# Two-layer model with gated linear attention, recurrent mixing and squared-ReLU MLPs

A Trainium2 kernel in raw Bass, and a series of changes to it. Each change is traced through the code, then its result is given.

The kernel runs two layers over 512 tokens, each made of a norm, a mixing part, an output projection and a squared-ReLU MLP, and it ends with a final norm. Weights arrive in chunks through two `w_raw` slots; ScalarE copies a high part into `w_hi`, GpSimd subtracts to obtain `w_lo`, and PE forms each product tile from three matmuls per block of 128 rows. Product tiles are numbered by `FIRST_TILE` and alternate between PSUM banks 0 and 1, while other products and the norm sums use banks 2 to 7. ScalarE and VectorE read the tiles, and the counts `gemm_done` (tile finished) and `gemm_evac0`/`gemm_evac1` (bank released) order PE against its readers. All other ordering between engines and DMAs is written by hand with semaphores.

## The inputs

The reference program's inputs, by name, type and shape:

~~~text
x: float32 [1, 512, 1024]
norm_mix: float32 [2, 1024]
norm_ffn: float32 [2, 1024]
w_up: float32 [2, 1024, 4096]
w_down: float32 [2, 4096, 1024]
norm_final: float32 [1024]
even_w_in: float32 [1, 1024, 2576]
even_w_out: float32 [1, 1024, 1024]
gla_w_alpha2: float32 [1, 16, 256]
gla_b_alpha: float32 [1, 256]
gla_norm: float32 [1, 512]
sgu_ln_g: float32 [1, 512]
sgu_ln_b: float32 [1, 512]
sgu_w: float32 [1, 4, 128, 128]
sgu_b: float32 [1, 4, 128]
odd_w_in: float32 [1, 1024, 2720]
odd_w_out: float32 [1, 1024, 1024]
rwkv_mu: float32 [1, 1696]
rwkv_w0: float32 [1, 512]
rwkv_w2: float32 [1, 32, 512]
rwkv_a0: float32 [1, 512]
rwkv_a2: float32 [1, 32, 512]
rwkv_g2: float32 [1, 96, 512]
rwkv_k_k: float32 [1, 512]
rwkv_k_a: float32 [1, 512]
rwkv_r_k: float32 [1, 8, 64]
rwkv_gn_g: float32 [1, 512]
rwkv_gn_b: float32 [1, 512]
conv_w: float32 [1, 31, 512]
conv_b: float32 [1, 512]
conv_ln_g: float32 [1, 512]
conv_ln_b: float32 [1, 512]
~~~

## The kernel

This version passes the check below. Parts that the changes do not touch are left out, as marked.

~~~python
import concourse.bass as bass
from concourse import mybir
from contextlib import ExitStack
import numpy as np
D = 1024
SEQ = 512
FF = 4 * D
P = 128
KD = D // P
TT = SEQ // P
GLA_CHUNK = 64
RW_CHUNK = 128
TAPS = 31
CT = 4
HALF_K = FF // 2 // P
EXP_HALF = float(np.exp(-0.5))
LEVELS = 7
MIX0 = [1, 4, 4, 2, 2, 4, 4, 4, 4, 4, 4]
MIX1 = [2] * 11
OUTP = [2] * 4
MLPC = ([2] * 8 + [1] * 8) * 2
TILES = MIX0 + OUTP + MLPC + MIX1 + OUTP + MLPC
CHUNKS = len(TILES)
ROWS = [0, 2, 4, 3, 14, 15, 5, 7, 6, 1, 16, 17, 8, 10, 9, 18, 19, 11, 13, 12, 20, 21]
FIRST_TILE = [sum(TILES[:n]) for n in range(CHUNKS + 1)]
# ... lines 26 to 30 left out
COLS = {}
# ... lines 32 to 36 left out
NCOL = sum(n for _, n in COLS.values())
MSRC, MCOLS = {}, {}
# ... lines 39 to 42 left out
NSRC = sum(n for _, n in MSRC.values())
NMASK = sum(n for _, n in MCOLS.values())
def build(nc, xT_in, weights, cols_in, mats_in, masks_in, sgu_ln_in, sgu_w_in, alpha_w_in, low_w_in, out):
    f32, f32r, u8 = mybir.dt.float32, mybir.dt.float32r, mybir.dt.uint8
    ALU, ACT, AX = mybir.AluOpType, mybir.ActivationFunctionType, mybir.AxisListType
    MUL, ADD, SUB = ALU.mult, ALU.add, ALU.subtract
    ctx = ExitStack()
    with ctx:
        def tensors(stack):
            def sb(name, shape, dt=f32):
                return stack.enter_context(nc.sbuf_tensor(name, shape, dt))
            return sb
# ... lines 55 to 67 left out
        IDENT, ONES, BLK = mats[:, 0, :], mats[:, 1, :], mats[:, 2, :]
        EPS_RMS, EPS_LN, EPS_GN, ONE = (eps[:, i:i + 1] for i in range(4))
        def col(name, i=0):
            at = COLS[name][0] + i
            return cols[:, at:at + 1]
        def mask(name, a=0, b=512):
            at = MCOLS[name][0]
            return masks[:, at + a:at + b]
# ... lines 76 to 91 left out
        with ExitStack() as own:
# ... lines 93 to 113 left out
            S = sb("S", [P, 8, 2, P])
# ... lines 115 to 123 left out
        with ExitStack() as own:
            sb = tensors(own)
            AR = sb("AR", [P, 2, TT, 2, P])
# ... lines 127 to 132 left out
            SC = sb("SC", [P, 8, 512])
            X = sb("X", [P, 8, P])
            XT = sb("XT", [P, 8, P])
            TX = sb("TX", [P, 8, P])
# ... lines 137 to 154 left out
            G = sb("G", [P, P])
            U = sb("U", [P, P])
# ... lines 157 to 161 left out
        ps = ctx.enter_context(nc.psum_tensor("ps", [P, 8, 512], f32))
        def bank(b, a=0, c=512):
            return ps[:, b, a:c]
        def as2(ap, B):
            return ap.rearrange("p (q b) -> p q b", b=B)
        sems = {}
        def s(name):
            if name not in sems:
                sems[name] = ctx.enter_context(nc.semaphore(name))
            return sems[name]
        block = ctx.enter_context(nc.Block())
        def half_of(t, b, B, side):
            v = t[:, :, :].rearrange("p y (q h b) -> p (y q) h b", h=2, b=B)
            q = P // (2 * B)
            return v[:, 4 * b * q:4 * (b + 1) * q, side, :]
        def half_of_one(t, yy, B, side):
            return t[:, yy, :].rearrange("p (q h b) -> p q h b", h=2, b=B)[:, :, side, :]
        def freed(g, i=0):
            return s(f"gemm_evac{g % 2}"), g // 2 + i
        def evacuated(g, i=0):
            return s(f"gemm_evac{g % 2}"), g // 2 + 1 + i
        NORMS = ["norm_mix0", "norm_ffn0", "norm_mix1", "norm_ffn1", "norm_final"]
        ORDER0 = [("alpha",), ("tok", "v", 0, 0), ("loga",), ("tok", "v", 0, 1), ("tok", "v", 0, 2), ("logb",),
                  ("tok", "v", 0, 3)] + [("tok", "v", 1, t) for t in range(4)]
        ORDER0 += [("k", 0), ("k", 1), ("q", 0), ("q", 1)]
        ORDER0 += [("tok", "sv", 0, 0), ("ktok", 0), ("ktok", 1)] + [("tok", "sv", 0, t) for t in range(1, 4)]
        ORDER0 += [("att", 0)]
        for t in range(4):
            ORDER0 += [("tok", "sv", 1, t), ("kv", 2 * t)] + ([("kv", 2 * t + 1)] if t < 3 else []) + [("ln", t)]
            if t == 0:
                ORDER0 += [("att", 1)]
# ... lines 193 to 202 left out
        TOK = {"v": (v_tok, 1), "sv": (sv, 5), "u": (u_tok, 7), "g": (g_tok, 9)}
        def quarters(tiles):
            return [("slice", t, q) for t in tiles for q in range(4)]
        def taps_in(c, counts):
            ends = [sum(counts[:i + 1]) for i in range(len(counts))]
            return [[("taps", c, e - n, e)] if n else [] for n, e in zip(counts, ends)]
# ... lines 209 to 213 left out
        FILL = {0: [5, 7, 6, 1, 16, 17], 1: [8, 10, 9, 18, 19], 2: [11, 13, 12], 3: [20, 21]}
        SCORE_N = {0: [1] * 6, 1: [1] * 6, 2: [1, 1, 1, 1, 0, 1], 3: [2, 2, 1, 1, 1, 1]}
        LEVEL_N = {0: [1] * 6, 1: [1] * 6, 2: [1, 1, 1, 1, 0, 0], 3: [0] * 6}
        STATE_N = {0: [2, 1] * 4, 1: [1] * 8, 2: [1, 0, 1, 0, 1, 0, 0, 0], 3: [0] * 8}
        LEVEL_TAPS = {0: [5, 5, 2, 4, 1, 2, 3], 1: [5, 5, 2, 2, 1, 1, 3], 2: [5, 5, 2, 2, 1, 1, 3],
# ... lines 219 to 221 left out
            def fill(n):
                took = gaps[:n]
                del gaps[:n]
                return took
# ... lines 226 to 264 left out
        M_TILES = [0, 1, 2, 4, 5, 6, 7, 3]
        POS1 = {t: i for i, t in enumerate(ROWS)}
        RKV = ["k", "v", "r"]
        def g1(t):
            return FIRST_TILE[N_MIX1] + POS1[t]
# ... lines 270 to 275 left out
        ORDER1 = order + pieces
        def mu_col(t):
            if t < 2:
                return col("mu_low", t)
            return col("mu_" + RKV[(t - 2) % 3], (t - 2) // 3)
        @block.sync
        def _(sp):
            for k in range(0, KD, 2):
                sp.dma_start(x[:, k, :], xT_in[:, k, :]).then_inc(s(f"x_loaded{k}"), 16)
            for n in range(2):
                sp.dma_start(w_raw[:, n, :], weights[n, :, :]).then_inc(s(f"raw_loaded{n}"), 16)
            sp.dma_start(masks_f[:, :], masks_in).then_inc(s("masks_loaded"), 16)
            sp.dma_start(low_w[:, :, :], low_w_in).then_inc(s("low_w_loaded"), 16)
            sp.wait_ge(s("lo_done"), 1)
            sp.dma_start(w_raw[:, 0, :], weights[2, :, :]).then_inc(s("raw_loaded0"), 16)
            sp.wait_ge(s("h_ready"), KD)
            sp.wait_ge(s("mask_bytes"), len(MSRC))
            sp.dma_start(alpha_w[:, :], alpha_w_in).then_inc(s("alpha_w_loaded"), 16)
            sp.dma_start(sgu_ln[:, :, :], sgu_ln_in).then_inc(s("sgu_ln_loaded"), 16)
            sp.dma_start(sgu_w[:, :, :], sgu_w_in).then_inc(s("sgu_w_loaded"), 16)
            sp.wait_ge(s("lo_done"), 2)
            sp.dma_start(w_raw[:, 1, :], weights[3, :, :]).then_inc(s("raw_loaded1"), 16)
            with sp.Fori(2, CHUNKS // 2) as n:
                for j in range(2):
                    sp.wait_ge(s("lo_done"), 2 * n + (j - 1))
                    sp.dma_start(w_raw[:, j, :], weights[bass.ds(2 * n + j, 1), :, :].rearrange("a p n -> (a p) n"))\
                      .then_inc(s(f"raw_loaded{j}"), 16)
            for k in range(KD):
                sp.wait_ge(s("out_ready"), k + 1)
                sp.dma_start(out[:, k, :], hf[:, k % 3, :]).then_inc(s(f"stored{k % 3}"), 16)
            for r in range(3):
                sp.wait_ge(s(f"stored{r}"), 16 * len(range(r, KD, 3)))
        @block.gpsimd
        def _(pool):
            for k in range(3, KD, 2):
                pool.wait_ge(s("sq_odd"), k // 2 + 1)
                if k > 3:
                    pool.wait_ge(s("odd_sum"), k // 2 - 1)
                pool.tensor_tensor(x_sq[:, 1, :], x_sq[:, 1, :], x_sq[:, k, :], ADD).then_inc(s("odd_sum"), 1)
            with pool.Fori(0, CHUNKS // 2) as n:
                for j in range(2):
                    pool.wait_ge(s("hi_done"), 2 * n + (j + 1))
                    pool.tensor_tensor(w_lo[:, j, :], w_raw[:, j, :], w_hi[:, j, :].bitcast(f32), SUB)\
                        .then_inc(s("lo_done"), 1)
        @block.scalar
        def _(act):
            def cut_hi(n, i=None, j=0):
                it = 0 if i is None else i
                act.wait_ge(s(f"raw_loaded{n % 2}"), it * 16 + 16 * (n // 2 + 1))
                if n >= 2:
                    act.wait_ge(s("gemm_done"), it * j + FIRST_TILE[n - 1])
                act.activation(w_hi[:, n % 2, :], w_raw[:, n % 2, :], ACT.Copy).then_inc(s("hi_done"), 1)
            def load_sqrt(m):
                act.activation(early[:, m:m + 1], EPS_RMS, ACT.Sqrt)
            def norm(m):
                act.wait_ge(s("stat_done"), m + 1)
                act.activation(rms[:, :].rearrange("p (t n) -> p t n", n=1), ps[:, 2:6, 0:1], ACT.Sqrt, bias=EPS_RMS, scale=1.0 / D).then_inc(s("std_done"), 1)
                if m == 4:
                    return
                if m == 0:
                    cut_hi(1)
                for k in range(KD):
                    act.wait_ge(s("hf_done"), 8 * m + k + 1)
                    act.activation(h_hi[:, k, :], hf[:, k % 3, :], ACT.Copy).then_inc(s("h_hi_done"), 1)
            def mlp(layer):
                n0 = N_MLP1 if layer else N_MLP0
                for half in range(2):
                    nu, nd = n0 + 16 * half, n0 + 16 * half + 8
                    r0 = (2 * layer + half) * 16
                    with act.Fori(0, 4) as i:
                        for j in range(2):
                            for t in range(2):
                                g = FIRST_TILE[nu] + 2 * j + t
                                act.wait_ge(s("gemm_done"), i * 4 + (g + 1))
                                act.activation(relu[:, g % 2, :], bank(g % 2), ACT.Relu).then_inc(s("relu_done"), 1)
                            if j == 0:
                                cut_hi_loop(nu + 2, i, 4)
                            else:
                                cut_hi_loop(nu + 3, i, 4)
                    last = layer == 1 and half == 1
                    with act.Fori(0, 3 if last else 4) as i:
                        for j in range(2):
                            cut_hi_loop(nd + 2 + j, i, 2)
            def cut_hi_loop(n, i, per):
                act.wait_ge(s(f"raw_loaded{n % 2}"), i * 16 + 16 * (n // 2 + 1))
                act.wait_ge(s("gemm_done"), i * per + FIRST_TILE[n - 1])
                act.activation(w_hi[:, n % 2, :], w_raw[:, n % 2, :], ACT.Copy).then_inc(s("hi_done"), 1)
            for k in range(1, KD, 2):
                act.dma_start(x[:, k, :], xT_in[:, k, :]).then_inc(s(f"x_loaded{k}"), 16)
# ... lines 365 to 374 left out
            def alpha():
                act.wait_ge(s("gemm_done"), 1)
                act.activation(alrT[:, :], ps[0:16, 0, :], ACT.Copy).then_inc(s("gemm_evac0"), 1)
                cut_hi(2)
            def loga():
                for c in range(2):
                    act.wait_ge(s("z_done"), c + 1)
                    act.activation(zb[:, c, :], bank(2 + c), ACT.Identity, bias=col("b_alpha", c)).then_inc(s("zb_done"), 1)
                    act.wait_ge(s("zb_done"), c + 1)
                    act.activation(zl[:, c, :], zb[:, c, :], ACT.Abs).then_inc(s("zl_done"), 1)
# ... lines 385 to 390 left out
            def logb():
                for c in range(2):
                    act.wait_ge(s("bsum_done"), 2 * c + 1)
                    act.activation(e_neg[:, c, :], bsum[:, c, :], ACT.Exp, scale=-1.0 / 16).then_inc(s("eneg_done"), 1)
                    act.activation(e_pos[:, c, :], bsum[:, c, :], ACT.Exp, scale=1.0 / 16).then_inc(s("epos_done"), 1)
                    act.wait_ge(s("bsum_done"), 2 * c + 2)
                    act.activation(e_end[:, c, :], zb[:, c, :], ACT.Exp, scale=1.0 / 16).then_inc(s("eend_done"), 1)
            def tok(kind, half, t):
# ... lines 399 to 403 left out
                act.activation(dst[:, t, 256 * half:256 * half + 256], bank(g % 2, 0, 256), fn)\
                   .then_inc(s(f"gemm_evac{g % 2}"), 1)
                if t == 3:
                    cut_hi(n + 2)
            def kq(kind, c):
                if c == 1:
                    cut_hi((3 if kind == "k" else 4) + 2)
            def ktok_(c):
                act.wait_ge(s("ktr_done"), c + 1)
                act.activation(k_tok[:, 2 * c:2 * c + 2, :], bank(4 + c).rearrange("p (t n) -> p t n", n=256),
                               ACT.Copy).then_inc(s("ktok_done"), 1)
            def ln(t):
                act.wait_ge(s("ln_mv_done"), t + 1)
                act.activation(ln_sd[:, t:t + 1], ln_mv[:, t, 1:2], ACT.Sqrt, bias=EPS_LN).then_inc(s("ln_sd_done"), 1)
            def gla_o(t):
                act.wait_ge(s("o_done"), t + 1)
                if t:
                    act.wait_ge(s("oq_done"), t)
                act.activation(o_sb[:, :].rearrange("p (a n) -> p a n", a=2), ps[:, 4:6, 0:256],
                               ACT.Copy).then_inc(s("osb_done"), 1)
                act.wait_ge(s("oms_done"), t + 1)
                act.activation(o_sd[:, t, :], o_ms[:, t, :], ACT.Sqrt, bias=EPS_RMS, scale=1.0 / P).then_inc(s("osd_done"), 1)
            def m_hi(kk, b, count, scale=1.0):
                act.wait_ge(s("mtr_done"), count)
                act.activation(h_hi[:, kk, :], bank(b), ACT.Copy, scale=scale).then_inc(s("m_hi_done"), 1)
            steps = {"alpha": alpha, "loga": loga, "logb": logb, "tok": tok, "k": lambda c: kq("k", c), "q": lambda c: kq("q", c),
                     "ktok": ktok_, "ln": ln, "gla_o": gla_o}
# ... lines 431 to 442 left out
            mlp(0)
            norm(2)
            def slice_(t, q):
                if q != 3:
                    return
                g = g1(t)
                act.wait_ge(s("gemm_done"), g + 1)
                if t < 14:
                    i = [u for u in ROWS if u < 14].index(t)
                    act.wait_ge(s("zeroed"), 1)
                    if i >= 2:
                        act.wait_ge(s("dsh_done"), i - 1)
                    act.activation(psh[:, i % 2, 1:SEQ + 1], bank(g % 2), ACT.Copy).then_inc(s("psh_done"), 1)
                    if t == 0:
                        act.wait_ge(*evacuated(g))
                        act.activation(low0[0:32, :], low0[0:32, :], ACT.Tanh).then_inc(s("low_act"), 1)
                    if t == 1:
                        act.wait_ge(*evacuated(g))
                        act.activation(low1[:, :], low1[:, :], ACT.Sigmoid).then_inc(s("low_act"), 1)
                elif t % 2 == 0:
                    c = (t - 14) // 2
                    act.wait_ge(*evacuated(g - 1))
                    act.activation(sgate[:, :], bank(g % 2), ACT.Sigmoid).then_inc(s(f"gemm_evac{g % 2}"), 1)
            def cut(n, part):
                if part == 0:
                    act.wait_ge(s(f"raw_loaded{n % 2}"), 16 * (n // 2 + 1))
                    act.wait_ge(s("gemm_done"), FIRST_TILE[n - 1])
                at = slice(512 * part, 512 * part + 512)
                i = act.activation(w_hi[:, n % 2, at], w_raw[:, n % 2, at], ACT.Copy)
                if part == 3:
                    i.then_inc(s("hi_done"), 1)
            def zw(c):
                act.wait_ge(s("zw_done"), c + 1)
                if c:
                    act.wait_ge(s("rk_done"), c)
                act.activation(t_a[:, :], bank(6), ACT.Sigmoid, bias=col("w0", c)).then_inc(s("sw_done"), 1)
            def za(c):
                act.wait_ge(s("za_done"), c + 1)
                act.activation(t_e[:, :], bank(6), ACT.Sigmoid, bias=col("a0", c)).then_inc(s("a_done"), 1)
            def decay(c, i):
                if i == 1:
# ... lines 484 to 492 left out
            def ksq(c):
                act.wait_ge(*evacuated(g1(2 + 3 * c)))
                act.activation(t_f[:, :], kx[:, :], ACT.Square, scale=col("k_k", c)).then_inc(s("ksq_done"), 1)
            def ks(c):
                act.wait_ge(s("ksum_done"), c + 1)
                act.activation(t_f[:, :], bank(6), ACT.Sqrt).then_inc(s("knorm_done"), 1)
            def scores(c, i):
                if i == 0:
                    if c:
                        act.wait_ge(s("y_mm"), 4 * c)
                    for t in (X, XT):
                        act.activation(t[:, :, :], mats[:, 0:1, :].broadcast_to([P, 8, P]), ACT.Copy).then_inc(s("x_id"), 1)
                if i == 5:
                    for b, (dst, name) in enumerate(((vtok, "vtok_done"), (btok, "btok_done"), (ktok, "ktok1_done"))):
# ... lines 507 to 509 left out
            def tx(c, lv, b):
                B = 1 << lv
                at = (c * 6 + lv - 1) * 2 + b
                act.wait_ge(s("tx_mm"), at + 1)
                act.activation(half_of(TX, b, B, 0), as2(bank(2 + b, 0, 256), B), ACT.Copy)\
                   .then_inc(s("tx_done"), 1)
            def g_(c, n):
                act.wait_ge(s("g_mm"), 4 * c + n + 1)
                act.activation(G[:, :].rearrange("p (a n) -> p a n", a=2), ps[:, 2:4, 0:64], ACT.Copy).then_inc(s("g_done"), 1)
            def u_(c, n):
                act.wait_ge(s("u_mm"), 4 * c + n + 1)
                act.activation(U[:, :], bank(2, 128, 256), ACT.Copy).then_inc(s("u_done"), 1)
            def ysb(c):
                act.wait_ge(s("y_mm"), 4 * c + 4)
                if c:
                    act.wait_ge(s("ym_done"), c)
                act.activation(y[:, :], bank(7), ACT.Copy).then_inc(s("y_sb"), 1)
# ... lines 527 to 550 left out
            def m(i):
                k = M_TILES[i]
                act.wait_ge(s("gemm_done"), FIRST_TILE[N_OUT1])
                if k < CT:
                    act.wait_ge(s("ym_done"), k + 1)
# ... lines 556 to 573 left out
        def _(pe):
            def cuts(slot, blk, k, m_hi_, m_lo_):
                a, b = w_hi[:, slot, blk * P:blk * P + P], w_lo[:, slot, blk * P:blk * P + P]
                return ((a, m_hi_), (a, m_lo_), (b, m_hi_))
            def tile(g, slot, t, ks, hi, lo, i=0, per=0, q=None, wait_k=None):
                K = len(ks)
                lot = range(K) if q is None else range(q * K // 4, (q + 1) * K // 4)
                for k in lot:
                    if wait_k is not None:
                        pe.wait_ge(*wait_k(k))
                    for m, (w, r) in enumerate(cuts(slot, t * K + k, k, hi[:, k, :], lo[:, k, :])):
                        if k == 0 and m == 0:
                            if not isinstance(i, int) or g >= 2:
                                pe.wait_ge(s(f"gemm_evac{g % 2}"), per * i + g // 2)
                        mm = pe.matmul(bank(g % 2), w, r, start=(k == 0 and m == 0), stop=(k == K - 1 and m == 2))
                if lot[-1] == K - 1:
                    mm.then_inc(s("gemm_done"), 1)
            def token_sums(src, start, stop):
                for t in range(TT):
                    mm = pe.matmul(ps[:, 2 + t, 0:1], src[:, t * P:t * P + P], ONES[:, 0:1], start=start, stop=stop)
                return mm
            def stat(m):
                if m:
                    pe.wait_ge(s("ssq_step"), 8 * m)
                    token_sums(ssq, True, False)
                    pe.wait_ge(s("xsq_done"), 8 * m)
                    token_sums(xsq, False, True).then_inc(s("stat_done"), 1)
# ... lines 601 to 609 left out
            def mlp(layer):
                n0 = N_MLP1 if layer else N_MLP0
                m = 2 * layer + 1
                for half in range(2):
                    nu, nd = n0 + 16 * half, n0 + 16 * half + 8
                    gu, gd = FIRST_TILE[nu], FIRST_TILE[nd]
                    def first_up(wait_k):
                        pe.wait_ge(s("lo_done"), nu + 1)
                        for k in range(KD):
                            pe.wait_ge(*wait_k(k))
                            for t in range(2):
                                if k == 0:
                                    pe.wait_ge(*freed(gu + t))
                                for m_, (w, r) in enumerate(cuts(nu % 2, t * KD + k, k, h_hi[:, k, :], h_lo[:, k, :])):
                                    mm = pe.matmul(bank((gu + t) % 2), w, r, start=(k == 0 and m_ == 0),
                                                   stop=(k == KD - 1 and m_ == 2))
                                if k == KD - 1:
                                    mm.then_inc(s("gemm_done"), 1)
                    def up(i, j, wait_k=None):
                        pe.wait_ge(s("lo_done"), 2 * i + (nu + j + 1))
                        for t in range(2):
                            tile(gu + 2 * j + t, (nu + j) % 2, t, range(KD), h_hi, h_lo, i, 2,
                                 wait_k=wait_k if t == 0 else None)
                    if half == 0:
                        first_up(lambda k: (s("h_ready"), 8 * m + k + 1))
                        up(0, 1)
                        start = 1
# ... lines 637 to 642 left out
                    for j in range(2):
                        pe.wait_ge(s("lo_done"), nd + j + 1)
                        pe.wait_ge(s("relu_done"), relus - 1 + j)
                        for k in range(HALF_K):
                            if j == 0:
                                pe.wait_ge(*evacuated(gd - HALF_K + k))
                            for m_, (w, r) in enumerate(cuts((nd + j) % 2, k, k, f_hi[:, k, :], f_lo[:, k, :])):
                                mm = pe.matmul(bank((gd + j) % 2), w, r, start=(k == 0 and m_ == 0),
                                               stop=(k == HALF_K - 1 and m_ == 2))
                        mm.then_inc(s("gemm_done"), 1)
                    with pe.Fori(1, 4) as i:
                        for j in range(2):
                            pe.wait_ge(s("lo_done"), 2 * i + (nd + j + 1))
                            tile(gd + j, (nd + j) % 2, 0, range(HALF_K), f_hi, f_lo, i, 1)
            def out_proj(n0, n1, ready):
                for n in range(n0, n1):
                    pe.wait_ge(s("lo_done"), n + 1)
                    for t in range(2):
                        tile(FIRST_TILE[n] + t, n % 2, t, range(KD), h_hi, h_lo,
                             wait_k=ready if n == n0 and t == 0 else None)
            pe.wait_ge(s("mats_loaded"), 16)
            stat(0)
            def alpha():
                pe.wait_ge(s("lo_done"), 1)
                tile(0, 0, 0, range(KD), h_hi, h_lo, wait_k=lambda k: (s("h_ready"), k + 1))
            def loga():
                pe.wait_ge(s("alpha_w_loaded"), 16)
                pe.wait_ge(s("gemm_evac0"), 1)
                for c in range(2):
                    pe.matmul(bank(2 + c), alpha_w[:, c * P:c * P + P], alrT[:, :], start=True, stop=True)\
                      .then_inc(s("z_done"), 1)
            def tok(kind, half, t):
                n = TOK[kind][1] + half
                if t == 0:
# ... lines 677 to 686 left out
            def kq(n, c):
                if c == 0:
                    pe.wait_ge(s("lo_done"), n + 1)
                tile(FIRST_TILE[n] + c, n % 2, c, range(KD), h_hi, h_lo)
            def ktok_(c):
                pe.wait_ge(s("kst_done"), 2)
                for t in range(2):
                    for ch in range(2):
                        tt = 2 * c + t
                        mm = pe.transpose(bank(4 + c, 256 * t + P * ch, 256 * t + P * ch + P),
                                          k_st[:, ch, tt * P:tt * P + P], IDENT)
                mm.then_inc(s("ktr_done"), 1)
# ... lines 699 to 751 left out
            def m_tr(src, i, b, count):
                for t in range(TT):
                    mm = pe.transpose(bank(b, P * t, P * t + P), src[:, t, P * i:P * i + P], IDENT)
                mm.then_inc(s("mtr_done"), 1)
# ... lines 756 to 775 left out
            def slice_(t, q):
                g = g1(t)
                at = g - FIRST_TILE[N_MIX1]
                n = N_MIX1 + at // 2
                if at % 2 == 0 and q == 0:
                    pe.wait_ge(s("lo_done"), n + 1)
                tile(g, n % 2, at % 2, range(KD), h_hi, h_lo, q=q,
                     wait_k=(lambda k: (s("h_ready"), 16 + k + 1)) if t == 0 else None)
            def zw(c):
                pe.wait_ge(s("low_w_loaded"), 16)
                pe.wait_ge(s("low_act"), 1)
                if c:
                    pe.wait_ge(s("score_done"), 8 * c)
                pe.matmul(bank(6), low_w[0:32, 0, c * P:c * P + P], low0[0:32, :], start=True, stop=True)\
                  .then_inc(s("zw_done"), 1)
            def za(c):
                pe.wait_ge(s("sw_done"), c + 1)
                pe.matmul(bank(6), low_w[32:64, 0, c * P:c * P + P], low0[32:64, :], start=True, stop=True)\
                  .then_inc(s("za_done"), 1)
            def ks(c):
                pe.wait_ge(s("ksq_done"), c + 1)
                pe.wait_ge(s("a_done"), c + 1)
                pe.matmul(bank(6), BLK, t_f[:, :], start=True, stop=True).then_inc(s("ksum_done"), 1)
            def bonus(c):
                pe.wait_ge(s("rk_done"), c + 1)
                pe.wait_ge(s("knorm_done"), c + 1)
                pe.matmul(bank(6), BLK, rx[:, :], start=True, stop=True).then_inc(s("bonus_mm"), 1)
# ... lines 803 to 834 left out
            def tx(c, lv, b):
                B = 1 << lv
# ... lines 837 to 845 left out
            def dx(c, lv, b):
                B = 1 << lv
# ... lines 848 to 871 left out
            def u_(c, n):
                pe.wait_ge(s("g_done"), 4 * c + n + 1)
                for h2 in range(2):
                    mm = pe.matmul(bank(2, 128 + 64 * h2, 192 + 64 * h2), XT[:, 2 * n + h2, :], G[:, 64 * h2:64 * h2 + 64],
                                   start=True, stop=True)
                mm.then_inc(s("u_mm"), 1)
# ... lines 878 to 920 left out
            def out_(t, a, b):
                n, g = N_OUT1, FIRST_TILE[N_OUT1] + t
                if a == 0:
                    pe.wait_ge(s("lo_done"), n + 1)
                    pe.wait_ge(*freed(g))
                for i in range(a, b):
                    k = M_TILES[i]
# ... lines 928 to 930 left out
                if b == KD:
                    mm.then_inc(s("gemm_done"), 1)
            steps = {"slice": slice_, "zw": zw, "za": za, "ks": ks, "bonus": bonus, "scores": scores, "tx": tx,
                     "dx": dx, "g": g_, "u": u_, "st": st, "post": post, "conv_ln": conv_ln, "out": out_}
# ... lines 935 to 942 left out
        def _(dve):
            tt, stt, ts = dve.tensor_tensor, dve.scalar_tensor_tensor, dve.tensor_scalar
            F = lambda ap: ap.bitcast(f32)
            def norm(m):
                dve.wait_ge(s("std_done"), m + 1)
                dve.reciprocal(rrms[:, :], rms[:, :]).then_inc(s("rrms_done"), 1)
                dve.wait_ge(s("rrms_done"), m + 1)
                for t in range(TT):
                    ts(diag[:, t, :], IDENT, rrms[:, t:t + 1], None, MUL).then_inc(s("diag_done"), 1)
                dve.wait_ge(s("spread_done"), m + 1)
                if m == 4:
                    for k in range(KD):
                        if k >= 3:
                            dve.wait_ge(s(f"stored{k % 3}"), 16 * (k // 3))
                        stt(hf[:, k % 3, :], x[:, k, :], col(NORMS[m], k), bank(6), MUL, MUL).then_inc(s("out_ready"), 1)
                    return
                def lo(k):
                    dve.wait_ge(s("h_hi_done"), 8 * m + k + 1)
                    tt(h_lo[:, k, :], hf[:, k % 3, :], F(h_hi[:, k, :]), SUB).then_inc(s("h_ready"), 1)
                for k in range(KD):
                    if k >= 3:
                        dve.wait_ge(s("h_ready"), 8 * m + k - 2)
                    stt(hf[:, k % 3, :], x[:, k, :], col(NORMS[m], k), bank(6), MUL, MUL).then_inc(s("hf_done"), 1)
                    if k:
                        lo(k - 1)
                lo(KD - 1)
            def residual(n0, m):
                dve.wait_ge(s("gemm_done"), FIRST_TILE[n0] + 1)
                dve.memset(ssq[:, :], 0.0).then_inc(s("ssq_step"), 1)
                for k in range(KD):
                    g = FIRST_TILE[n0] + k
                    dve.wait_ge(s("gemm_done"), g + 1)
                    tt(x[:, k, :], x[:, k, :], bank(g % 2), ADD).then_inc(s(f"gemm_evac{g % 2}"), 1)
                    dve.wait_ge(*evacuated(g))
                    dve.wait_ge(s("ssq_step"), 8 * (m - 1) + k + 1)
# ... lines 978 to 980 left out
                    dve.wait_ge(s("xsq_done"), 8 * (m - 1) + k + 1)
                    tt(ssq[:, :], ssq[:, :], xsq[:, :], ADD).then_inc(s("ssq_step"), 1)
            def mlp(layer):
                n0 = N_MLP1 if layer else N_MLP0
                m = 2 * layer + 2
                for half in range(2):
# ... lines 987 to 989 left out
                    with dve.Fori(0, 4) as i:
                        for c in range(4):
                            g = gu + c
                            dve.wait_ge(s("relu_done"), 4 * i + (r0 + c + 1))
                            tt(f_hi[:, bass.ds(4 * i + c, 1), :].rearrange("p a n -> p (a n)"), relu[:, g % 2, :],
                               relu[:, g % 2, :], MUL).then_inc(s("fhi_done"), 1)
                            sm, v = evacuated(g - 1)
                            dve.wait_ge(sm, 2 * i + v)
                            tt(f_sq[:, :], relu[:, g % 2, :], relu[:, g % 2, :], MUL).then_inc(s("fsq_done"), 1)
                            dve.wait_ge(s("fhi_done"), 4 * i + (r0 + c + 1))
                            dve.wait_ge(s("fsq_done"), 4 * i + (r0 + c + 1))
                            tt(f_lo[:, bass.ds(4 * i + c, 1), :].rearrange("p a n -> p (a n)"), f_sq[:, :],
                               F(f_hi[:, bass.ds(4 * i + c, 1), :].rearrange("p a n -> p (a n)")), SUB)\
                                .then_inc(s(f"gemm_evac{g % 2}"), 1)
                    if half == 1:
                        dve.memset(ssq[:, :], 0.0).then_inc(s("ssq_step"), 1)
                    def add(i, j):
                        g = gd + j
                        xk = x[:, bass.ds(2 * i + j, 1), :].rearrange("p a n -> p (a n)")
                        dve.wait_ge(s("gemm_done"), 2 * i + (g + 1))
                        tt(xk, xk, bank(g % 2), ADD).then_inc(s(f"gemm_evac{g % 2}"), 1)
                        if half == 1:
# ... lines 1012 to 1015 left out
                    def add_squares(i, j):
                        dve.wait_ge(s("xsq_done"), 2 * i + (8 * (m - 1) + j + 1))
                        tt(ssq[:, :], ssq[:, :], xsq[:, :], ADD).then_inc(s("ssq_step"), 1)
# ... lines 1019 to 1066 left out
            def k_(c):
                g = FIRST_TILE[3] + c
                dve.wait_ge(s("gemm_done"), g + 1)
                dve.wait_ge(s("eend_done"), c + 1)
                tt(k_st[:, c, :], e_end[:, c, :], bank(g % 2), MUL).then_inc(s("kst_done"), 1)
                tt(k_dec[:, c, :], e_neg[:, c, :], bank(g % 2), MUL).then_inc(s(f"gemm_evac{g % 2}"), 1)
            def q_(c):
                g = FIRST_TILE[4] + c
                dve.wait_ge(s("gemm_done"), g + 1)
                dve.wait_ge(s("epos_done"), c + 1)
                stt(q_dec[:, c, :], bank(g % 2), float(64 ** -0.5), e_pos[:, c, :], MUL, MUL)\
                    .then_inc(s(f"gemm_evac{g % 2}"), 1)
            def att_(t):
                dve.wait_ge(s("att_mm"), t + 1)
                if t >= 2:
                    dve.wait_ge(s("o_done"), t - 1)
                dve.copy_predicated(att[:, t % 2, 0:256], mask("gla", 0, 256), bank(6, 0, 256))
                dve.copy_predicated(att[:, t % 2, 256:512], mask("gla", 0, 256), bank(7, 0, 256))\
                   .then_inc(s("att_done"), 1)
# ... lines 1086 to 1125 left out
            def gla_n(t):
                dve.wait_ge(*evacuated(FIRST_TILE[9] + t))
                dve.wait_ge(*evacuated(FIRST_TILE[10] + t))
                dve.wait_ge(s("ors_done"), t + 1)
                dve.wait_ge(s("ov_done"), t + 1)
# ... lines 1131 to 1135 left out
            def sgu(t):
                dve.wait_ge(s("sgu_mm"), t + 1)
                dve.wait_ge(*evacuated(FIRST_TILE[8] + t))
                dve.wait_ge(*evacuated(FIRST_TILE[7] + t))
                for gg in range(4):
                    at = slice(P * gg, P * gg + P)
                    stt(u_tok[:, t, at], bank(3 - t % 2, P * gg, P * gg + P), col("sgu_b", gg), u_tok[:, t, at],
                        ADD, MUL).then_inc(s("ob_done"), 1)
            steps = {"loga": loga, "k": k_, "q": q_, "att": att_, "kv": kv, "ln": ln, "gla_o": gla_o,
                     "gla_n": gla_n, "sgu": sgu}
# ... lines 1146 to 1148 left out
            for i in range(4):
                dve.wait_ge(s("m_hi_done"), i + 1)
                tt(h_lo[:, 4 + i, :], bank(6 + i % 2), F(h_hi[:, 4 + i, :]), SUB).then_inc(s("m_lo_done"), 1)
            for i in range(4):
                dve.wait_ge(s("m_hi_done"), 5 + i)
# ... lines 1154 to 1159 left out
            dve.wait_ge(s("h_ready"), 3 * KD)
            dve.memset(psh[:, :, 0:1], 0.0).then_inc(s("zeroed"), 1)
            dve.memset(SC[:, :, :], 0.0).then_inc(s("zeroed"), 1)
            dve.memset(TX[:, :, :], 0.0).then_inc(s("zeroed"), 1)
            dve.memset(zpad[:, 0:TAPS - 1], 0.0).then_inc(s("zeroed"), 1)
            ts(om_ka[:, :], cols[:, COLS["k_a"][0]:COLS["k_a"][0] + 4], -1.0, 1.0, MUL, ADD).then_inc(s("zeroed"), 1)
            def slice_(t, q):
                if q != 3:
                    return
                g = g1(t)
                if t < 14:
                    i = [u for u in ROWS if u < 14].index(t)
                    dve.wait_ge(s("psh_done"), i + 1)
                    dve.wait_ge(*evacuated(g - 1))
                    tt(dsh[:, :], psh[:, i % 2, 0:SEQ], bank(g % 2), SUB).then_inc(s("dsh_done"), 1)
                    if t < 2:
                        dst = (low0, low1)[t]
                    else:
                        c = (t - 2) // 3
                        kind = RKV[(t - 2) % 3]
                        dst = {"k": kx, "v": vT, "r": rx}[kind]
                        if c and kind == "k":
                            dve.wait_ge(s("k2_done"), c)
                        if c and kind == "v":
                            dve.wait_ge(s("bonus_done"), c)
                            dve.wait_ge(s("tok_tr"), 3 * c)
                        if c and kind == "r":
                            dve.wait_ge(s("bonus_mm"), c)
                    dve.wait_ge(s("dsh_done"), i + 1)
                    stt(dst[:, :], dsh[:, :], mu_col(t), bank(g % 2), MUL, ADD).then_inc(s(f"gemm_evac{g % 2}"), 1)
                elif t % 2 == 1:
                    c = (t - 15) // 2
                    dve.wait_ge(*evacuated(g - 1))
                    dve.wait_ge(s("gemm_done"), g + 1)
                    dve.wait_ge(s("zeroed"), 5)
                    if c:
                        dve.wait_ge(s("tap_done"), TAPS * c)
                    tt(zpad[:, TAPS - 1:], sgate[:, :], bank(g % 2), MUL).then_inc(s(f"gemm_evac{g % 2}"), 1)
            def decay(c, i):
                if i == 0:
                    dve.wait_ge(s("sw_done"), c + 1)
                    if c:
                        dve.wait_ge(s("at_done"), c)
                        dve.wait_ge(s("kt_done"), c)
                    dve.tensor_tensor_scan(t_b[:, :], mask("reset128"), t_a[:, :], 0.0, MUL, ADD).then_inc(s("cum_step"), 1)
                    dve.wait_ge(s("cum_step"), 2 * c + 1)
                    b3 = t_b[:, :].rearrange("p (n t) -> p n t", t=P)
                    tt(t_c[:, :].rearrange("p (n t) -> p n t", t=P), b3, b3[:, :, 63:64].broadcast_to([P, TT, P]), SUB)\
                        .then_inc(s("cum_step"), 1)
                if i == 1:
                    dve.wait_ge(s("cum_step"), 2 * c + 2)
                    dve.wait_ge(s("emid_done"), c + 1)
                    tt(t_b[:, :], t_c[:, :], t_a[:, :], SUB).then_inc(s("ca_done"), 1)
                if i == 2:
                    dve.wait_ge(s("ep_done"), c + 1)
                    tt(dec[:, c % 2, 0:3], t_d[:, 127:SEQ - P:P], emid[:, c % 2, 1:4], MUL).then_inc(s("dec_done"), 1)
            def ks(c):
                dve.wait_ge(s("knorm_done"), c + 1)
                ts(t_f[:, :], t_f[:, :], 1e-12, None, ALU.max).then_inc(s("kn_step"), 1)
                dve.wait_ge(s("kn_step"), 2 * c + 1)
                dve.reciprocal(t_f[:, :], t_f[:, :]).then_inc(s("kn_step"), 1)
                dve.wait_ge(s("kn_step"), 2 * c + 2)
                stt(t_f[:, :], kx[:, :], col("k_k", c), t_f[:, :], MUL, MUL).then_inc(s("kk_done"), 1)
            def dyn(c, part):
                ar = AR[:, c % 2, :, :, :]
                n3 = lambda ap: ap.rearrange("p (n t) -> p n t", t=P)
                if part == 0:
                    dve.wait_ge(s("kk_done"), c + 1)
                    dve.wait_ge(s("ea_done"), c + 1)
                    stt(ar[:, :, 0, :], n3(t_f[:, :]), -1.0, n3(t_b[:, :]), MUL, MUL).then_inc(s("at_done"), 1)
                    dve.wait_ge(s("a_done"), c + 1)
                    dve.wait_ge(s("at_done"), c + 1)
                    tt(t_f[:, :], t_f[:, :], t_e[:, :], MUL).then_inc(s("ab_done"), 1)
                    dve.wait_ge(s("ab_done"), c + 1)
                    dve.wait_ge(s("zeroed"), 5)
                    ts(t_e[:, :], t_e[:, :], col("k_a", c), om_ka[:, c:c + 1], MUL, ADD).then_inc(s("ak_done"), 1)
                    dve.wait_ge(s("en_done"), c + 1)
                    if c:
# ... lines 1238 to 1249 left out
            def bonus(c):
                dve.wait_ge(s("bonus_mm"), c + 1)
                dve.wait_ge(*evacuated(g1(3 + 3 * c)))
                tt(ym[:, c, :], vT[:, :], bank(6), MUL).then_inc(s("bonus_done"), 1)
# ... lines 1254 to 1274 left out
            def dx(c, lv, b):
                B = 1 << lv
# ... lines 1277 to 1339 left out
            def m(i):
                k = M_TILES[i]
                dve.wait_ge(s("m_hi_done"), KD + i + 1)
                src = ym[:, k, :] if k < CT else cv[:, k - CT, :]
                tt(h_lo[:, k, :], src, F(h_hi[:, k, :]), SUB).then_inc(s("m_lo_done"), 1)
# ... lines 1345 to 1353 left out
def _both(w, a, b):
    t = np.stack([w[:, a], w[:, b]])
    return t.reshape(2, KD, P, P).transpose(2, 0, 1, 3).reshape(P, 2048)
def _tok(w, c0):
    return w[:, c0:c0 + 256].reshape(KD, P, 256).transpose(1, 0, 2).reshape(P, 2048)
def _down(w, half, d):
    r = HALF_K * P
    return w[half * r:(half + 1) * r, d * P:d * P + P].reshape(HALF_K, P, P).transpose(1, 0, 2).reshape(P, 2048)
def _weights(i):
    R = lambda c: list(range(c, c + P))
# ... lines 1364 to 1369 left out
    def rest(w_out, up, down):
        r = [_both(w_out, R(256 * n), R(256 * n + 128)) for n in range(4)]
        for half in range(2):
            r += [_both(up, R(2048 * half + 256 * n), R(2048 * half + 256 * n + 128)) for n in range(8)]
            r += [_down(down, half, d) for d in range(KD)]
        return r
# ... lines 1376 to 1389 left out
    def put(name, v):
        at, n = COLS[name]
        c[:, at:at + n] = v
# ... lines 1393 to 1408 left out
def _masks():
    p, t = np.arange(P)[:, None], np.arange(P)[None, :]
    m = np.zeros((P, NSRC), np.float32)
    def put(name, v):
        at, n = MSRC[name]
        m[:, at:at + n] = v
# ... lines 1415 to 1418 left out
    for lv in range(LEVELS):
        B = 1 << lv
# ... lines 1421 to 1424 left out
def kernel(**inputs):
# ... lines 1426 to 1438 left out
    args = [nc.dram_tensor("in_" + k, a.shape, mybir.dt.from_np(a.dtype), kind="ExternalInput").ap()
            for k, a in arrays.items()]
    args.append(nc.dram_tensor("outT", (P, KD, SEQ), mybir.dt.float32, kind="ExternalOutput").ap())
# ... lines 1442 to 1445 left out
~~~

## The check

Each version is built for the chip and then run in the instruction-level simulator with its race detector on. The run must end, and the outputs must be finite and agree with the reference within bounds. A version can fail by a data race (a PSUM bank conflict among them), a semaphore race, a deadlock, NaN or inf, wrong values, a read of memory that it has not written, or a refusal by the build. The simulator fills memory that was never written with NaN and refuses most reads of bytes that still belong to an earlier tile.

## Change 1, to the kernel above

~~~diff
--- before.py
+++ after.py
@@ -176,8 +176,11 @@
             return v[:, 4 * b * q:4 * (b + 1) * q, side, :]
         def half_of_one(t, yy, B, side):
             return t[:, yy, :].rearrange("p (q h b) -> p q h b", h=2, b=B)[:, :, side, :]
-        def freed(g, i=0):
-            return s(f"gemm_evac{g % 2}"), g // 2 + i
+        SIDE_BY_SIDE = [FIRST_TILE[n] + t for n in (N_MLP0, N_MIX1, N_MLP1) for t in range(2)]
+        def gb(g):
+            return 4 + g % 2 if g in SIDE_BY_SIDE else g % 2
+        def freed(g):
+            return s(f"gemm_evac{g % 2}"), g // 2 - (1 if g - 2 in SIDE_BY_SIDE else 0)
         def evacuated(g, i=0):
             return s(f"gemm_evac{g % 2}"), g // 2 + 1 + i
         NORMS = ["norm_mix0", "norm_ffn0", "norm_mix1", "norm_ffn1", "norm_final"]
@@ -452,7 +455,7 @@
                     act.wait_ge(s("zeroed"), 1)
                     if i >= 2:
                         act.wait_ge(s("dsh_done"), i - 1)
-                    act.activation(psh[:, i % 2, 1:SEQ + 1], bank(g % 2), ACT.Copy).then_inc(s("psh_done"), 1)
+                    act.activation(psh[:, i % 2, 1:SEQ + 1], bank(gb(g)), ACT.Copy).then_inc(s("psh_done"), 1)
                     if t == 0:
                         act.wait_ge(*evacuated(g))
                         act.activation(low0[0:32, :], low0[0:32, :], ACT.Tanh).then_inc(s("low_act"), 1)
@@ -583,9 +586,11 @@
                         pe.wait_ge(*wait_k(k))
                     for m, (w, r) in enumerate(cuts(slot, t * K + k, k, hi[:, k, :], lo[:, k, :])):
                         if k == 0 and m == 0:
-                            if not isinstance(i, int) or g >= 2:
+                            if not isinstance(i, int):
                                 pe.wait_ge(s(f"gemm_evac{g % 2}"), per * i + g // 2)
-                        mm = pe.matmul(bank(g % 2), w, r, start=(k == 0 and m == 0), stop=(k == K - 1 and m == 2))
+                            elif g >= 2:
+                                pe.wait_ge(*freed(g))
+                        mm = pe.matmul(bank(gb(g) if isinstance(i, int) else g % 2), w, r, start=(k == 0 and m == 0), stop=(k == K - 1 and m == 2))
                 if lot[-1] == K - 1:
                     mm.then_inc(s("gemm_done"), 1)
             def token_sums(src, start, stop):
@@ -621,7 +626,7 @@
                                 if k == 0:
                                     pe.wait_ge(*freed(gu + t))
                                 for m_, (w, r) in enumerate(cuts(nu % 2, t * KD + k, k, h_hi[:, k, :], h_lo[:, k, :])):
-                                    mm = pe.matmul(bank((gu + t) % 2), w, r, start=(k == 0 and m_ == 0),
+                                    mm = pe.matmul(bank(gb(gu + t)), w, r, start=(k == 0 and m_ == 0),
                                                    stop=(k == KD - 1 and m_ == 2))
                                 if k == KD - 1:
                                     mm.then_inc(s("gemm_done"), 1)
@@ -952,9 +957,7 @@
                 dve.wait_ge(s("spread_done"), m + 1)
                 if m == 4:
                     for k in range(KD):
-                        if k >= 3:
-                            dve.wait_ge(s(f"stored{k % 3}"), 16 * (k // 3))
-                        stt(hf[:, k % 3, :], x[:, k, :], col(NORMS[m], k), bank(6), MUL, MUL).then_inc(s("out_ready"), 1)
+                        stt(x[:, k, :], x[:, k, :], col(NORMS[m], k), bank(6), MUL, MUL).then_inc(s("out_ready"), 1)
                     return
                 def lo(k):
                     dve.wait_ge(s("h_hi_done"), 8 * m + k + 1)
@@ -1171,7 +1174,7 @@
                     i = [u for u in ROWS if u < 14].index(t)
                     dve.wait_ge(s("psh_done"), i + 1)
                     dve.wait_ge(*evacuated(g - 1))
-                    tt(dsh[:, :], psh[:, i % 2, 0:SEQ], bank(g % 2), SUB).then_inc(s("dsh_done"), 1)
+                    tt(dsh[:, :], psh[:, i % 2, 0:SEQ], bank(gb(g)), SUB).then_inc(s("dsh_done"), 1)
                     if t < 2:
                         dst = (low0, low1)[t]
                     else:
@@ -1186,7 +1189,7 @@
                         if c and kind == "r":
                             dve.wait_ge(s("bonus_mm"), c)
                     dve.wait_ge(s("dsh_done"), i + 1)
-                    stt(dst[:, :], dsh[:, :], mu_col(t), bank(g % 2), MUL, ADD).then_inc(s(f"gemm_evac{g % 2}"), 1)
+                    stt(dst[:, :], dsh[:, :], mu_col(t), bank(gb(g)), MUL, ADD).then_inc(s(f"gemm_evac{g % 2}"), 1)
                 elif t % 2 == 1:
                     c = (t - 15) // 2
                     dve.wait_ge(*evacuated(g - 1))
~~~

The first two product tiles of `N_MLP0`, `N_MIX1` and `N_MLP1` are assigned to PSUM banks 4 and 5 with a new `freed` count, and the final norm writes its result into `x`. Two things are to be checked: whether ScalarE's `mlp` reads each tile from the bank `first_up` wrote, and whether the `sp` output DMAs read the buffer that the final norm writes.

`FIRST_TILE[N_MLP0]` is 45, so `gb` gives bank 5 to tile 45 and bank 4 to tile 46, and `first_up` writes them there. ScalarE's loop still takes `bank(g % 2)`: its first `Relu`, released by `gemm_done` at 46, reads bank 1 for tile 45.

PE meanwhile goes on to `up(0, 1)`, whose `tile` call for tile 47 writes bank 1. Its wait is `freed(47)`, which is `gemm_evac1` at 47 // 2 - 1 = 22. That count was reached when tile 43 left the bank, and `first_up` had already waited for it. The `lo_done` wait concerns chunk `nu + 1`, while the loop's own cuts begin at `nu + 2`. Nothing orders PE's write of bank 1 against the `Relu` read, and the Trainium skill's PSUM page makes two engines on one bank and quadrant a collision.

At `m == 4` VectorE writes `x[:, k, :]`, but `sp` still stores `hf[:, k % 3, :]`. This second fault, a stale output, comes at the kernel's end; the bank conflict is met in the first MLP.

Verdict: it fails with a data race.

Result: the version failed with a data race.

~~~text
PsumBankConflict: PSUM bank conflict (core 0): Activation READ(ps) and the earlier PE WRITE(ps) both use PSUM bank 1, partitions 0-31, and nothing orders them: the earlier instruction is PE instruction #1330 and engine Activation is only synchronized with PE instructions through #1311. Two engines may not access one 2048-byte PSUM bank within the same 32-partition quadrant at the same time, reads included and whether or not their bytes overlap (here partitions 0-127 on PE and 0-127 on Activation): the bank is one single-ported RAM per partition and the hardware does not arbitrate. On trn2 the NEFF runs to completion and NRT reports TRAINIUM_NC_ERROR_TYPE_PSUM_COLLISION (NRT_EXEC_COMPLETED_WITH_ERR, code 1004), a colliding read can return corrupted data and a colliding Activation or DVE write is mostly dropped; measured for every pairing of a PE write, an Activation read or write and a DVE read or write in one block, clean across quadrants and across banks. Order the two with a semaphore wait, or put them on different banks. (neuron-cc's scheduler fences such pairs, in a pass concourse does not run; Tile serializes the accesses to each PSUM bank.)
[cut]
~~~

## Change 2, to the kernel above

~~~diff
--- before.py
+++ after.py
@@ -176,8 +176,11 @@
             return v[:, 4 * b * q:4 * (b + 1) * q, side, :]
         def half_of_one(t, yy, B, side):
             return t[:, yy, :].rearrange("p (q h b) -> p q h b", h=2, b=B)[:, :, side, :]
-        def freed(g, i=0):
-            return s(f"gemm_evac{g % 2}"), g // 2 + i
+        SIDE_BY_SIDE = [FIRST_TILE[n] + t for n in (N_MLP0, N_MIX1, N_MLP1) for t in range(2)]
+        def gb(g):
+            return 4 + g % 2 if g in SIDE_BY_SIDE else g % 2
+        def freed(g):
+            return s(f"gemm_evac{g % 2}"), g // 2 - (1 if g - 2 in SIDE_BY_SIDE else 0)
         def evacuated(g, i=0):
             return s(f"gemm_evac{g % 2}"), g // 2 + 1 + i
         NORMS = ["norm_mix0", "norm_ffn0", "norm_mix1", "norm_ffn1", "norm_final"]
@@ -302,9 +305,8 @@
                       .then_inc(s(f"raw_loaded{j}"), 16)
             for k in range(KD):
                 sp.wait_ge(s("out_ready"), k + 1)
-                sp.dma_start(out[:, k, :], hf[:, k % 3, :]).then_inc(s(f"stored{k % 3}"), 16)
-            for r in range(3):
-                sp.wait_ge(s(f"stored{r}"), 16 * len(range(r, KD, 3)))
+                sp.dma_start(out[:, k, :], x[:, k, :]).then_inc(s("stored"), 16)
+            sp.wait_ge(s("stored"), 16 * KD)
         @block.gpsimd
         def _(pool):
             for k in range(3, KD, 2):
@@ -342,7 +344,17 @@
                 for half in range(2):
                     nu, nd = n0 + 16 * half, n0 + 16 * half + 8
                     r0 = (2 * layer + half) * 16
-                    with act.Fori(0, 4) as i:
+                    if half == 0:
+                        for u in range(4):
+                            g = FIRST_TILE[nu] + u
+                            act.wait_ge(s("gemm_done"), g + 1)
+                            if u >= 2:
+                                act.wait_ge(s("fhi_done"), r0 + u - 1)
+                                act.wait_ge(s("fsq_done"), r0 + u - 1)
+                            act.activation(relu[:, g % 2, :], bank(gb(g)), ACT.Relu).then_inc(s("relu_done"), 1)
+                            if u % 2:
+                                cut_hi(nu + 2 + u // 2)
+                    with act.Fori(1 - half, 4) as i:
                         for j in range(2):
                             for t in range(2):
                                 g = FIRST_TILE[nu] + 2 * j + t
@@ -452,7 +464,7 @@
                     act.wait_ge(s("zeroed"), 1)
                     if i >= 2:
                         act.wait_ge(s("dsh_done"), i - 1)
-                    act.activation(psh[:, i % 2, 1:SEQ + 1], bank(g % 2), ACT.Copy).then_inc(s("psh_done"), 1)
+                    act.activation(psh[:, i % 2, 1:SEQ + 1], bank(gb(g)), ACT.Copy).then_inc(s("psh_done"), 1)
                     if t == 0:
                         act.wait_ge(*evacuated(g))
                         act.activation(low0[0:32, :], low0[0:32, :], ACT.Tanh).then_inc(s("low_act"), 1)
@@ -952,9 +964,7 @@
                 dve.wait_ge(s("spread_done"), m + 1)
                 if m == 4:
                     for k in range(KD):
-                        if k >= 3:
-                            dve.wait_ge(s(f"stored{k % 3}"), 16 * (k // 3))
-                        stt(hf[:, k % 3, :], x[:, k, :], col(NORMS[m], k), bank(6), MUL, MUL).then_inc(s("out_ready"), 1)
+                        stt(x[:, k, :], x[:, k, :], col(NORMS[m], k), bank(6), MUL, MUL).then_inc(s("out_ready"), 1)
                     return
                 def lo(k):
                     dve.wait_ge(s("h_hi_done"), 8 * m + k + 1)
@@ -1171,7 +1181,7 @@
                     i = [u for u in ROWS if u < 14].index(t)
                     dve.wait_ge(s("psh_done"), i + 1)
                     dve.wait_ge(*evacuated(g - 1))
-                    tt(dsh[:, :], psh[:, i % 2, 0:SEQ], bank(g % 2), SUB).then_inc(s("dsh_done"), 1)
+                    tt(dsh[:, :], psh[:, i % 2, 0:SEQ], bank(gb(g)), SUB).then_inc(s("dsh_done"), 1)
                     if t < 2:
                         dst = (low0, low1)[t]
                     else:
@@ -1186,7 +1196,7 @@
                         if c and kind == "r":
                             dve.wait_ge(s("bonus_mm"), c)
                     dve.wait_ge(s("dsh_done"), i + 1)
-                    stt(dst[:, :], dsh[:, :], mu_col(t), bank(g % 2), MUL, ADD).then_inc(s(f"gemm_evac{g % 2}"), 1)
+                    stt(dst[:, :], dsh[:, :], mu_col(t), bank(gb(g)), MUL, ADD).then_inc(s(f"gemm_evac{g % 2}"), 1)
                 elif t % 2 == 1:
                     c = (t - 15) // 2
                     dve.wait_ge(*evacuated(g - 1))
~~~

ScalarE and VectorE readers select banks through `gb`, ScalarE's first `mlp` pass is unrolled with waits on `fhi_done` and `fsq_done`, and the output is normed and stored from `x`. Two things are to be checked: whether `tile` and `first_up` write each `SIDE_BY_SIDE` tile to the bank its readers use, and whether each `x` store starts only after its slice's final write.

`SIDE_BY_SIDE` holds tiles 45, 46, 93, 94, 123 and 124, and `gb` returns 5 for the odd ones and 4 for the even ones. `tile` still writes `bank(g % 2)` and `first_up` still writes `bank((gu + t) % 2)`, so tile 45 goes to bank 1 and tile 46 to bank 0. The unrolled `Relu` reads banks 5 and 4.

Its wait, `gemm_done` at 46, stands behind PE's earlier writes of those banks, because the Trainium skill's TensorE page has matmuls complete in program order. The read is therefore ordered, and it is finite: `ktok_` had filled all 512 columns of both banks, and `token_sums` rewrote column 0. It is not the MLP's product, though, and the first two blocks of `f_hi` and `f_lo` come from squares of leftovers. The `psh` and `dsh` reads of tiles 93 and 94 miss in the same way.

For the stores, the `stt` that last writes `x[:, k, :]` raises `out_ready`, `sp` waits for k + 1, and `stored` ends at 16 × 8 = 128. That place holds; the stores carry wrong numbers.

Verdict: it gives wrong values.

Result: the version gave wrong values.

~~~text
output 0 (1, 512, 1024): relative error 1.397e+00 (under 2e-2 is asked for); farthest at (0, 258, 351): -3.6122233867645264 for 3.044698715209961
~~~

## Change 3, to the kernel above

~~~diff
--- before.py
+++ after.py
@@ -176,8 +176,11 @@
             return v[:, 4 * b * q:4 * (b + 1) * q, side, :]
         def half_of_one(t, yy, B, side):
             return t[:, yy, :].rearrange("p (q h b) -> p q h b", h=2, b=B)[:, :, side, :]
-        def freed(g, i=0):
-            return s(f"gemm_evac{g % 2}"), g // 2 + i
+        SIDE_BY_SIDE = [FIRST_TILE[n] + t for n in (N_MLP0, N_MIX1, N_MLP1) for t in range(2)]
+        def gb(g):
+            return 4 + g % 2 if g in SIDE_BY_SIDE else g % 2
+        def freed(g):
+            return s(f"gemm_evac{g % 2}"), g // 2 - (1 if g - 2 in SIDE_BY_SIDE else 0)
         def evacuated(g, i=0):
             return s(f"gemm_evac{g % 2}"), g // 2 + 1 + i
         NORMS = ["norm_mix0", "norm_ffn0", "norm_mix1", "norm_ffn1", "norm_final"]
@@ -302,9 +305,8 @@
                       .then_inc(s(f"raw_loaded{j}"), 16)
             for k in range(KD):
                 sp.wait_ge(s("out_ready"), k + 1)
-                sp.dma_start(out[:, k, :], hf[:, k % 3, :]).then_inc(s(f"stored{k % 3}"), 16)
-            for r in range(3):
-                sp.wait_ge(s(f"stored{r}"), 16 * len(range(r, KD, 3)))
+                sp.dma_start(out[:, k, :], x[:, k, :]).then_inc(s("stored"), 16)
+            sp.wait_ge(s("stored"), 16 * KD)
         @block.gpsimd
         def _(pool):
             for k in range(3, KD, 2):
@@ -342,7 +344,17 @@
                 for half in range(2):
                     nu, nd = n0 + 16 * half, n0 + 16 * half + 8
                     r0 = (2 * layer + half) * 16
-                    with act.Fori(0, 4) as i:
+                    if half == 0:
+                        for u in range(4):
+                            g = FIRST_TILE[nu] + u
+                            act.wait_ge(s("gemm_done"), g + 1)
+                            if u >= 2:
+                                act.wait_ge(s("fhi_done"), r0 + u - 1)
+                                act.wait_ge(s("fsq_done"), r0 + u - 1)
+                            act.activation(relu[:, g % 2, :], bank(gb(g)), ACT.Relu).then_inc(s("relu_done"), 1)
+                            if u % 2:
+                                cut_hi(nu + 2 + u // 2)
+                    with act.Fori(1 - half, 4) as i:
                         for j in range(2):
                             for t in range(2):
                                 g = FIRST_TILE[nu] + 2 * j + t
@@ -452,7 +464,7 @@
                     act.wait_ge(s("zeroed"), 1)
                     if i >= 2:
                         act.wait_ge(s("dsh_done"), i - 1)
-                    act.activation(psh[:, i % 2, 1:SEQ + 1], bank(g % 2), ACT.Copy).then_inc(s("psh_done"), 1)
+                    act.activation(psh[:, i % 2, 1:SEQ + 1], bank(gb(g)), ACT.Copy).then_inc(s("psh_done"), 1)
                     if t == 0:
                         act.wait_ge(*evacuated(g))
                         act.activation(low0[0:32, :], low0[0:32, :], ACT.Tanh).then_inc(s("low_act"), 1)
@@ -583,9 +595,11 @@
                         pe.wait_ge(*wait_k(k))
                     for m, (w, r) in enumerate(cuts(slot, t * K + k, k, hi[:, k, :], lo[:, k, :])):
                         if k == 0 and m == 0:
-                            if not isinstance(i, int) or g >= 2:
+                            if not isinstance(i, int):
                                 pe.wait_ge(s(f"gemm_evac{g % 2}"), per * i + g // 2)
-                        mm = pe.matmul(bank(g % 2), w, r, start=(k == 0 and m == 0), stop=(k == K - 1 and m == 2))
+                            elif g >= 2:
+                                pe.wait_ge(*freed(g))
+                        mm = pe.matmul(bank(gb(g) if isinstance(i, int) else g % 2), w, r, start=(k == 0 and m == 0), stop=(k == K - 1 and m == 2))
                 if lot[-1] == K - 1:
                     mm.then_inc(s("gemm_done"), 1)
             def token_sums(src, start, stop):
@@ -952,9 +966,7 @@
                 dve.wait_ge(s("spread_done"), m + 1)
                 if m == 4:
                     for k in range(KD):
-                        if k >= 3:
-                            dve.wait_ge(s(f"stored{k % 3}"), 16 * (k // 3))
-                        stt(hf[:, k % 3, :], x[:, k, :], col(NORMS[m], k), bank(6), MUL, MUL).then_inc(s("out_ready"), 1)
+                        stt(x[:, k, :], x[:, k, :], col(NORMS[m], k), bank(6), MUL, MUL).then_inc(s("out_ready"), 1)
                     return
                 def lo(k):
                     dve.wait_ge(s("h_hi_done"), 8 * m + k + 1)
@@ -1171,7 +1183,7 @@
                     i = [u for u in ROWS if u < 14].index(t)
                     dve.wait_ge(s("psh_done"), i + 1)
                     dve.wait_ge(*evacuated(g - 1))
-                    tt(dsh[:, :], psh[:, i % 2, 0:SEQ], bank(g % 2), SUB).then_inc(s("dsh_done"), 1)
+                    tt(dsh[:, :], psh[:, i % 2, 0:SEQ], bank(gb(g)), SUB).then_inc(s("dsh_done"), 1)
                     if t < 2:
                         dst = (low0, low1)[t]
                     else:
@@ -1186,7 +1198,7 @@
                         if c and kind == "r":
                             dve.wait_ge(s("bonus_mm"), c)
                     dve.wait_ge(s("dsh_done"), i + 1)
-                    stt(dst[:, :], dsh[:, :], mu_col(t), bank(g % 2), MUL, ADD).then_inc(s(f"gemm_evac{g % 2}"), 1)
+                    stt(dst[:, :], dsh[:, :], mu_col(t), bank(gb(g)), MUL, ADD).then_inc(s(f"gemm_evac{g % 2}"), 1)
                 elif t % 2 == 1:
                     c = (t - 15) // 2
                     dve.wait_ge(*evacuated(g - 1))
~~~

`tile` and the tile readers select banks through `gb`, `tile` waits on the new `freed`, ScalarE's first `mlp` pass is unrolled, and the output goes through `x`. Two things are to be checked: whether `first_up` writes its two tiles to the banks the unrolled `Relu` reads, and whether the bank `tile` writes after the lowered `freed` count holds nothing still to be read.

For layer 0 `gu` is 45. `first_up` does not go through `tile`: its own matmul names `bank((gu + t) % 2)`, so tile 45 lands in bank 1 and tile 46 in bank 0. The unrolled `Relu` takes `bank(gb(g))`, banks 5 and 4. Those hold leftovers, since `ktok_` filled their 512 columns and `token_sums` rewrote column 0. `gemm_done` at 46 puts the read behind these writes, so it is ordered and finite but not the product. Layer 1 repeats this with tiles 123 and 124.

`tile` for tile 47 writes bank 1 after `freed(47)`, `gemm_evac1` at 22, which covers tile 43. Bank 1 then holds the product of tile 45, which no instruction reads, so its overwrite collides with nothing and the product is lost. In the mix, tiles 93 and 94 do pass through `tile` into banks 5 and 4, where `psh` and `dsh` read them; tile 95 waits for 46, the evacuation of tile 91 from bank 1. This place holds.

The first two row blocks of each MLP's hidden layer are therefore squares of unrelated data, and the output is wrong.

Verdict: it gives wrong values.

Result: the version gave wrong values.

~~~text
output 0 (1, 512, 1024): relative error 1.397e+00 (under 2e-2 is asked for); farthest at (0, 258, 351): -3.6133179664611816 for 3.0447030067443848
~~~

## Change 4, to the kernel above

~~~diff
--- before.py
+++ after.py
@@ -176,8 +176,11 @@
             return v[:, 4 * b * q:4 * (b + 1) * q, side, :]
         def half_of_one(t, yy, B, side):
             return t[:, yy, :].rearrange("p (q h b) -> p q h b", h=2, b=B)[:, :, side, :]
-        def freed(g, i=0):
-            return s(f"gemm_evac{g % 2}"), g // 2 + i
+        SIDE_BY_SIDE = [FIRST_TILE[n] + t for n in (N_MLP0, N_MIX1, N_MLP1) for t in range(2)]
+        def gb(g):
+            return 4 + g % 2 if g in SIDE_BY_SIDE else g % 2
+        def freed(g):
+            return s(f"gemm_evac{g % 2}"), g // 2 - (1 if g - 2 in SIDE_BY_SIDE else 0)
         def evacuated(g, i=0):
             return s(f"gemm_evac{g % 2}"), g // 2 + 1 + i
         NORMS = ["norm_mix0", "norm_ffn0", "norm_mix1", "norm_ffn1", "norm_final"]
@@ -302,9 +305,8 @@
                       .then_inc(s(f"raw_loaded{j}"), 16)
             for k in range(KD):
                 sp.wait_ge(s("out_ready"), k + 1)
-                sp.dma_start(out[:, k, :], hf[:, k % 3, :]).then_inc(s(f"stored{k % 3}"), 16)
-            for r in range(3):
-                sp.wait_ge(s(f"stored{r}"), 16 * len(range(r, KD, 3)))
+                sp.dma_start(out[:, k, :], x[:, k, :]).then_inc(s("stored"), 16)
+            sp.wait_ge(s("stored"), 16 * KD)
         @block.gpsimd
         def _(pool):
             for k in range(3, KD, 2):
@@ -342,7 +344,17 @@
                 for half in range(2):
                     nu, nd = n0 + 16 * half, n0 + 16 * half + 8
                     r0 = (2 * layer + half) * 16
-                    with act.Fori(0, 4) as i:
+                    if half == 0:
+                        for u in range(4):
+                            g = FIRST_TILE[nu] + u
+                            act.wait_ge(s("gemm_done"), g + 1)
+                            if u >= 2:
+                                act.wait_ge(s("fhi_done"), r0 + u - 1)
+                                act.wait_ge(s("fsq_done"), r0 + u - 1)
+                            act.activation(relu[:, g % 2, :], bank(gb(g)), ACT.Relu).then_inc(s("relu_done"), 1)
+                            if u % 2:
+                                cut_hi(nu + 2 + u // 2)
+                    with act.Fori(1 - half, 4) as i:
                         for j in range(2):
                             for t in range(2):
                                 g = FIRST_TILE[nu] + 2 * j + t
@@ -452,7 +464,7 @@
                     act.wait_ge(s("zeroed"), 1)
                     if i >= 2:
                         act.wait_ge(s("dsh_done"), i - 1)
-                    act.activation(psh[:, i % 2, 1:SEQ + 1], bank(g % 2), ACT.Copy).then_inc(s("psh_done"), 1)
+                    act.activation(psh[:, i % 2, 1:SEQ + 1], bank(gb(g)), ACT.Copy).then_inc(s("psh_done"), 1)
                     if t == 0:
                         act.wait_ge(*evacuated(g))
                         act.activation(low0[0:32, :], low0[0:32, :], ACT.Tanh).then_inc(s("low_act"), 1)
@@ -583,9 +595,11 @@
                         pe.wait_ge(*wait_k(k))
                     for m, (w, r) in enumerate(cuts(slot, t * K + k, k, hi[:, k, :], lo[:, k, :])):
                         if k == 0 and m == 0:
-                            if not isinstance(i, int) or g >= 2:
+                            if not isinstance(i, int):
                                 pe.wait_ge(s(f"gemm_evac{g % 2}"), per * i + g // 2)
-                        mm = pe.matmul(bank(g % 2), w, r, start=(k == 0 and m == 0), stop=(k == K - 1 and m == 2))
+                            elif g >= 2:
+                                pe.wait_ge(*freed(g))
+                        mm = pe.matmul(bank(gb(g) if isinstance(i, int) else g % 2), w, r, start=(k == 0 and m == 0), stop=(k == K - 1 and m == 2))
                 if lot[-1] == K - 1:
                     mm.then_inc(s("gemm_done"), 1)
             def token_sums(src, start, stop):
@@ -621,7 +635,7 @@
                                 if k == 0:
                                     pe.wait_ge(*freed(gu + t))
                                 for m_, (w, r) in enumerate(cuts(nu % 2, t * KD + k, k, h_hi[:, k, :], h_lo[:, k, :])):
-                                    mm = pe.matmul(bank((gu + t) % 2), w, r, start=(k == 0 and m_ == 0),
+                                    mm = pe.matmul(bank(gb(gu + t)), w, r, start=(k == 0 and m_ == 0),
                                                    stop=(k == KD - 1 and m_ == 2))
                                 if k == KD - 1:
                                     mm.then_inc(s("gemm_done"), 1)
@@ -952,9 +966,7 @@
                 dve.wait_ge(s("spread_done"), m + 1)
                 if m == 4:
                     for k in range(KD):
-                        if k >= 3:
-                            dve.wait_ge(s(f"stored{k % 3}"), 16 * (k // 3))
-                        stt(hf[:, k % 3, :], x[:, k, :], col(NORMS[m], k), bank(6), MUL, MUL).then_inc(s("out_ready"), 1)
+                        stt(x[:, k, :], x[:, k, :], col(NORMS[m], k), bank(6), MUL, MUL).then_inc(s("out_ready"), 1)
                     return
                 def lo(k):
                     dve.wait_ge(s("h_hi_done"), 8 * m + k + 1)
@@ -1171,7 +1183,7 @@
                     i = [u for u in ROWS if u < 14].index(t)
                     dve.wait_ge(s("psh_done"), i + 1)
                     dve.wait_ge(*evacuated(g - 1))
-                    tt(dsh[:, :], psh[:, i % 2, 0:SEQ], bank(g % 2), SUB).then_inc(s("dsh_done"), 1)
+                    tt(dsh[:, :], psh[:, i % 2, 0:SEQ], bank(gb(g)), SUB).then_inc(s("dsh_done"), 1)
                     if t < 2:
                         dst = (low0, low1)[t]
                     else:
@@ -1186,7 +1198,7 @@
                         if c and kind == "r":
                             dve.wait_ge(s("bonus_mm"), c)
                     dve.wait_ge(s("dsh_done"), i + 1)
-                    stt(dst[:, :], dsh[:, :], mu_col(t), bank(g % 2), MUL, ADD).then_inc(s(f"gemm_evac{g % 2}"), 1)
+                    stt(dst[:, :], dsh[:, :], mu_col(t), bank(gb(g)), MUL, ADD).then_inc(s(f"gemm_evac{g % 2}"), 1)
                 elif t % 2 == 1:
                     c = (t - 15) // 2
                     dve.wait_ge(*evacuated(g - 1))
~~~

The first two tiles of `N_MLP0`, `N_MIX1` and `N_MLP1` move to banks 4 and 5 for writers and readers, with an adjusted `freed`, an unrolled `Relu` pass and output through `x`. Two things are to be checked: whether `fhi_done` and `fsq_done` protect each `relu` slot until its last read, and whether all other accesses to banks 4 and 5 are ordered against these tiles.

VectorE reads each `relu` slot twice, for `f_hi` and for `f_sq`; `f_lo` takes only `f_sq` and `f_hi`. Slots repeat from `u` = 2, where `fhi_done` and `fsq_done` must reach `r0 + u - 1`: 1, then 2, in layer 0. In layer 1 `r0` is 32, the 2 × 16 increments of the earlier halves. Both reads of tile `u` - 2 are then over. From `i` = 1 PE carries the order: tile 49 needs `gemm_evac1` at 24, raised by the `f_lo` of tile 47.

On banks 4 and 5, `token_sums` writes column 0 and `norm` reads it. `h_ready`, which `first_up` and `slice_` await, is raised behind that norm's `std_done`. Afterwards VectorE's squares need `relu_done`, and the `ssq_step` counts of the next `stat` follow them. In the mix, `zw` needs `low_act`, set after tile 93 is evacuated, and `ksq` waits for `evacuated(g1(2))`, tile 94, so `AR` is built later than both. VectorE fills `kx`, `rx` and `vT` from tiles 94, 95 and 96 in that order, so whatever PE takes from them also comes later than both.

The lowered `freed(47)`, 22, still covers tile 43, the previous owner of bank 1. Each store of `x` follows its `out_ready`.

Verdict: it passes the check.

Result: the version passed the check.
